# Two-block sequence model with gated linear attention, pooling, softmax attention and recurrence

A Trainium2 kernel in raw Bass, and a series of changes to it. Each change is traced through the code, then its result is given.

The sync engine streams weight units into the two slots of `raw`; the scalar engine rounds each into `whi`, GPSIMD forms the remainder `wlo`, and the tensor engine multiplies the parts into four rotating PSUM banks `acc`. The scalar and vector engines evict those banks and raise `acc_free0` to `acc_free3`, while four further banks `M` hold scores, sums and transposes. GLA heads, attention head pairs and recurrence heads run in `Fori` loops that overlap the projections of one head with the arithmetic of the previous one. SBUF buffers are placed by hand with `at`, and many share bytes across stages. Every order between engines comes from named semaphores, raised by `then_inc` and waited for through `W`.

## The inputs

The reference program's inputs, by name, type and shape:

~~~text
x: float32 [1, 512, 1024]
norm_mix: float32 [1, 1024]
w_in: float32 [1, 1024, 5664]
w_decay_up_fwd: float32 [1, 16, 512]
b_decay_fwd: float32 [1, 512]
w_decay_up_bwd: float32 [1, 16, 512]
b_decay_bwd: float32 [1, 512]
gla_norm: float32 [1, 1024]
w_branch_gla: float32 [1, 1024, 1024]
w_pool_group: float32 [1, 4, 128, 256]
pool_scale: float32 [1, 1024]
w_out: float32 [1, 1024, 1024]
norm_ffn: float32 [1, 1024]
w_ffn_in: float32 [1, 1024, 5632]
w_ffn_out: float32 [1, 2816, 1024]
norm_final: float32 [1024]
c_2: float32 [1, 1024]
w_ada_2: float32 [1, 1024, 3072]
b_ada_2: float32 [1, 3072]
norm_g_2: float32 [1, 1024]
w_in_2: float32 [1, 1024, 8192]
hgrn_onorm_g_2: float32 [1, 128]
w_branch_a_2: float32 [1, 512, 1024]
w_branch_b_2: float32 [1, 1024, 1024]
w_out_2: float32 [1, 1024, 1024]
rel_bias_2: float32 [32, 8]
hgrn_lb_2: float32 [2, 1024]
final_g_2: float32 [1024]
~~~

## The kernel

This version passes the check below. Parts that the changes do not touch are left out, as marked.

~~~python
import concourse.bass as bass
from concourse import mybir
from contextlib import ExitStack
import numpy as np
P = 128
DM = 1024
L = 512
KT = DM // P
TT = L // P
GLA_HEADS, DK, DV, CHUNK = 4, 128, 256, 64
NCH = L // CHUNK
RANK = 16
POOL_WINDOWS = (2, 4, 8, 16)
NG = len(POOL_WINDOWS)
PAD = 8
D_FF = 2816
FT = D_FF // P
A_HEADS, AE = 8, 64
AW = A_HEADS * AE
H_HEADS = 8
N_BUCKETS, MAX_DISTANCE = 32, 2048
PATTERNS = ((128, 1), (512, 4), (2048, 16))
NEG_INF = -1e30
EPS = 1e-6
LEVELS = 7
BW = 640
C_Q, C_K, C_V, C_R = 0, 512, 1024, 2048
C_LR = 3072
C_U = C_LR + 2 * RANK
C_GA = C_U + 512
C_GB = C_GA + DM
D_QA, D_KA, D_VA, D_ZA = 0, 512, 1024, 1536
D_QB, D_FB, D_IB, D_ZB = 2048, 3072, 4096, 5120
D_GA, D_GB = 6144, 7168
R_NM, R_GN, R_PS, R_NF, R_BF, R_BB, R_NG2, R_ADA = 0, 8, 16, 24, 32, 36, 40, 48
R_LB0, R_LB1, R_NFIN, R_C, R_ON, R_FG = 72, 80, 88, 96, 104, 105
U_LR, U_HEAD, U_C, U_POOL, U_BR, U_OUT = 0, 1, 17, 23, 24, 28
U_FIN, U_FOUT, U_ATT, U_HG, U_G2 = 32, 54, 70, 78, 94
U_BA, U_BB, U_OUT2, U_END = 102, 104, 108, 112
def first_tile(u):
    if u == 0:
# ... lines 42 to 53 left out
def shape_constants():
# ... lines 55 to 63 left out
    edge = np.zeros((NG, 2 * PAD), f)
    for g, w in enumerate(POOL_WINDOWS):
        for c in range(PAD):
            for side, pos in ((0, c), (1, L - PAD + c)):
# ... lines 68 to 81 left out
    return {"ident": ident, "masks": masks, "edge": edge, "hot": hot}
def build(nc, inp, out):
    f32, f32r, u8 = mybir.dt.float32, mybir.dt.float32r, mybir.dt.uint8
    ALU, ACT = mybir.AluOpType, mybir.ActivationFunctionType
    ds = bass.ds
    KB = 1024
    BASE = (nc.sbuf_base + 31) // 32 * 32
    def at(name, kb, shape, dt=f32):
        return nc.alloc_sbuf_tensor_at(name, shape, dt, offset=BASE + int(kb * KB))
    raw = at("raw", 0, [P, 2, 16 * P])
    whi = at("whi", 16, [P, 2, 16 * P], f32r)
    wlo = at("wlo", 32, [P, 2, 16 * P], f32r)
    hhi = at("hhi", 48, [P, KT, L], f32r)
    hlo = at("hlo", 64, [P, KT, L], f32r)
    xres = at("xres", 80, [P, KT, L])
    sig_ga = at("sig_ga", 80, [P, KT, L])
    S0 = 96
    ident = at("ident", S0, [P, P])
    ones = at("ones", S0 + .5, [P, P])
    vcol = at("vcol", S0 + 1, [P, P])
    masks = at("masks", S0 + 1.5, [P, LEVELS + 3, P], u8)
    mod = at("mod", S0 + 2.75, [P, 24])
    lbt = at("lbt", S0 + 3, [P, 6, 8])
    small = at("small", S0 + 3.25, [P, 32])
    edge = at("edge", S0 + 3.5, [P, NG, 2 * PAD])
    amax = at("amax", S0 + 3.75, [P, 2, TT])
    aden = at("aden", S0 + 4, [P, 2, TT])
    dec = at("dec", S0 + 4.25, [P, 2, NCH])
    relb = at("relb", S0 + 4.5, [P, A_HEADS])
    tick = at("tick", S0 + 5, [1, 1])
    A0 = 101.5
    eps_col = small[:, 0:1]
    silu_c = small[:, 8:16]
    g2_col = small[:, 16:24]
    xnat = at("xnat", A0 + 16, [P, TT, DM])
    vrow = at("vrow", A0 + 32, [P, P])
    hot = at("hot", A0 + 34, [N_BUCKETS + 1, BW])
    brow = at("brow", A0 + 37, [A_HEADS, BW])
    mask_src = at("mask_src", A0 + 88, [P, LEVELS + 3, P])
    wup = at("wup", A0 + 40, [2 * RANK, 2, L])
    nsq = at("nsq", A0, [P, 2, L])
    nacc = at("nacc", A0 + 4, [P, L])
    nrs = at("nrs", A0 + 6, [P, L])
    nht = at("nht", A0 + 8, [P, 2, L])
    b_all = at("b_all", A0, [P, 8, L])
    o_all = at("o_all", A0 + 16, [P, KT, L])
    lrT = at("lrT", A0 + 44, [2 * RANK, L])
    gq, gk = at("gq", A0 + 32, [P, L]), at("gk", A0 + 34, [P, L])
    lt = at("lt", A0 + 46, [P, 2, 2, L])
    gv = at("gv", A0 + 36, [P, TT, DV])
    gr = at("gr", A0 + 54, [P, 2, L])
    qe, ke = at("qe", A0 + 58, [P, 2, L]), at("ke", A0 + 62, [P, 2, L])
    kd = at("kd", A0 + 66, [P, 2, L])
    ex = at("ex", A0 + 70, [P, 3, L])
    kdT = at("kdT", A0 + 76, [P, 2, TT, P])
    ga_sc = at("ga_sc", A0 + 80, [P, TT, P])
    st = at("st", A0 + 82, [P, 2, NCH - 1, DV])
    rst = at("rst", A0 + 96, [P, L])
    gbm = at("gbm", A0, [P, KT, L])
# ... lines 141 to 161 left out
    apt = at("apt", A0 + 86, [P, TT, L])
    hq, hf = at("hq", A0 + 56, [P, L]), at("hf", A0 + 58, [P, L])
    hi_, hz = at("hi_", A0 + 60, [P, L]), at("hz", A0 + 62, [P, L])
    hk, hb = at("hk", A0 + 64, [P, L]), at("hb", A0 + 66, [P, L])
    hw = at("hw", A0 + 68, [P, LEVELS, L])
    hqe, hkd = at("hqe", A0 + 82, [P, L]), at("hkd", A0 + 84, [P, L])
    hkT = at("hkT", A0 + 86, [P, TT, P])
    hit = at("hit", A0 + 88, [P, TT, P])
    hsc = at("hsc", A0 + 90, [P, TT, P])
    hst = at("hst", A0 + 92, [P, TT - 1, P])
    hsq, hrs = at("hsq", A0 + 94, [P, L]), at("hrs", A0 + 96, [P, L])
    hrst = at("hrst", A0 + 98, [P, L])
    oahi = at("oahi", A0 + 88, [P, AW // P, L], f32r)
    oalo = at("oalo", A0 + 96, [P, AW // P, L], f32r)
    nhi = at("nhi", A0 + 56, [P, KT, L], f32r)
    nlo = at("nlo", A0 + 72, [P, KT, L], f32r)
    yT = at("yT", A0 + 16, [P, KT, L])
    ynat = at("ynat", A0 + 32, [P, TT, DM])
    x_dram = nc.dram_tensor("x_scratch", (P, KT * L), f32, kind="Internal").ap()
    bias_dram = nc.dram_tensor("bias_scratch", (A_HEADS, BW), f32, kind="Internal").ap()
    ctx = ExitStack()
    with ctx:
        acc = [ctx.enter_context(nc.psum_tensor(f"acc{b}", [P, L], f32)) for b in range(4)]
        M = [ctx.enter_context(nc.psum_tensor(f"mid{b}", [P, L], f32)) for b in range(4)]
        sems = {}
        def S(name):
            if name not in sems:
                sems[name] = ctx.enter_context(nc.semaphore(name))
            return sems[name]
        def W(eng, name, n):
            if isinstance(n, int) and n <= 0:
                return
            eng.wait_ge(S(name), n)
        def norm_base(n, what):
            if what in ("ht", "hi", "lo"):
                return KT * {0: 0, 1: 1, 3: 2}[n]
            return n * {"sq": KT, "acc": KT - 1}.get(what, 1)
        def cols(t, k):
            return t[:, ds(k, 1), :].rearrange("p a n -> p (a n)") if not isinstance(k, int) else t[:, k, :]
        def col(t, k):
            return t[:, ds(k, 1)] if not isinstance(k, int) else t[:, k:k + 1]
        def vtile(v):
            return v.rearrange("p (a b) -> p a b", b=P)
        def used_before(u, lin=None):
            if isinstance(u, int) and lin is None:
                return first_tile(u - 1) if u >= 2 else 0
            return lin
        def split_hi(act, u, slot, n=16 * P, lin=None):
            W(act, f"unit_in{slot}", unit_count(u, slot))
            W(act, "acc_full", used_before(u, lin))
            nc.scalar.activation(whi[:, slot, 0:n], raw[:, slot, 0:n], ACT.Copy).then_inc(S("unit_hi"), 1)
        def split_lo(pool, u, slot, n=16 * P):
            W(pool, "unit_hi", u + 1)
            nc.gpsimd.tensor_tensor(wlo[:, slot, 0:n], raw[:, slot, 0:n], whi[:, slot, 0:n].bitcast(f32),
                                    ALU.subtract).then_inc(S("unit_lo"), 1)
        def unit_count(u, slot):
            return 32 * (u // 2 + 1) if isinstance(u, int) else (u - slot) * 16 + 32
        def raw_free(sp, u):
            W(sp, "unit_lo", u - 1)
        def pe_tile(bank, slot, j, nk, ncol, xh, xl):
            for k in range(nk):
                h = whi[:, slot, k * ncol + j * P:k * ncol + (j + 1) * P]
# ... lines 224 to 238 left out
        def kview(w, c0, n):
            return w.rearrange("(k p) n -> p k n", p=P)[:, :, ds(c0, n)]
        def rawk(slot, nk, ncol, j0=0, n=None):
            return raw[:, slot, 0:nk * ncol].rearrange("p (k n) -> p k n", k=nk)[:, :, j0:j0 + (n or ncol)]
        def TL(u0, c, per=0, i=0):
            t = first_tile(u0) + c
            if isinstance(i, int):
                t += per * i
                return t % 4, t + 1, t // 4
            return t % 4, t + 1 + i * per, t // 4 + i * (per // 4)
# ... lines 249 to 252 left out
        def _(sp):
            def load(u, slot, src, nk=KT, ncol=2 * P):
                raw_free(sp, u)
                sp.dma_start(rawk(slot, nk, ncol), src).then_inc(S(f"unit_in{slot}"), 32)
            def load_pair(u, slot, w, ca, cb):
                raw_free(sp, u)
                sp.dma_start(rawk(slot, KT, 2 * P, 0, P), kview(w, ca, P)).then_inc(S(f"unit_in{slot}"), 16)
                sp.dma_start(rawk(slot, KT, 2 * P, P, P), kview(w, cb, P)).then_inc(S(f"unit_in{slot}"), 16)
# ... lines 261 to 265 left out
            def head_loads(h, u):
                load_pair(u, 1, w_in, C_Q + h * DK, C_K + h * DK)
                load(u + 1, 0, kview(w_in, C_GA + h * 256, 256))
                load(u + 2, 1, kview(w_in, C_V + h * DV, 256))
                load(u + 3, 0, kview(w_in, C_R + h * DV, 256))
            W(sp, "bias_row", 2)
            sp.dma_start(bias_dram, brow[:, :]).then_inc(S("bias_out"), 16)
            head_loads(0, 1)
            W(sp, "norm_ht", KT)
# ... lines 275 to 291 left out
            def ada_load(n, slot):
                W(sp, "ada_used", n - 1)
                sp.dma_start(ada[:, slot, :, :], kview(inp["w_ada_2"][0], n * P, P)).then_inc(S(f"ada_in{slot}"), 16)
# ... lines 295 to 309 left out
            def bias_load(i):
                W(sp, "logit", i * 8)
                W(sp, "bias_out", 16)
                sp.dma_start(abias[:, :, :], bass.AP(tensor=bias_dram.tensor, offset=i * (2 * BW),
                                                     ap=[[1, P], [BW, 2], [1, L]])).then_inc(S("bias_in"), 32)
            def att_loads(i):
                load_pair(U_ATT + i * 2, 0, w_in2, D_QA + i * P, D_KA + i * P)
                load_pair(U_ATT + 1 + i * 2, 1, w_in2, D_VA + i * P, D_ZA + i * P)
# ... lines 318 to 320 left out
            with sp.Fori(1, A_HEADS // 2) as i:
                att_loads(i)
                bias_load(i)
            with sp.Fori(0, H_HEADS) as h:
                load_pair(U_HG + h * 2, 0, w_in2, D_QB + h * P, D_FB + h * P)
                load_pair(U_HG + 1 + h * 2, 1, w_in2, D_IB + h * P, D_ZB + h * P)
# ... lines 327 to 332 left out
            for j in range(4):
                load(U_OUT2 + j, j % 2, kview(inp["w_out_2"][0], j * 256, 256))
            for t in range(TT):
                W(sp, "y_nat", 2 * (t + 1))
# ... lines 337 to 339 left out
        def _(act):
            A = nc.scalar.activation
# ... lines 342 to 355 left out
            act.dma_start(edge[:, :, :].rearrange("p g c -> p (g c)"),
                          bass.AP(tensor=e.tensor, offset=0, ap=[[0, P], [1, NG * 2 * PAD]])).then_inc(S("edge_in"), 16)
            act.dma_start(wup[0:RANK, 0, :], inp["w_decay_up_fwd"][0]).then_inc(S("wup_in"), 16)
            act.dma_start(wup[RANK:2 * RANK, 1, :], inp["w_decay_up_bwd"][0]).then_inc(S("wup_in"), 16)
            def added(u0, c):
                b, _, free = TL(u0, c)
                return f"acc_free{b}", free + 1
            def norm(n, src_ready):
                for k in range(KT):
                    W(act, *src_ready(k))
                    W(act, "norm_acc", norm_base(n, "acc") + k - 1)
                    A(nsq[:, k % 2, :], xres[:, k, :], ACT.Square).then_inc(S("norm_sq"), 1)
                W(act, "norm_sum", norm_base(n, "sum") + 1)
                A(nrs[:, :], M[3][:, :], ACT.Ln, bias=eps_col, scale=1.0 / DM).then_inc(S("norm_ln"), 1)
                W(act, "norm_ln", norm_base(n, "ln") + 1)
                A(nrs[:, :], nrs[:, :], ACT.Exp, scale=-0.5).then_inc(S("norm_rs"), 1)
# ... lines 372 to 390 left out
            for k in range(KT):
                W(act, "xT", k + 1)
                A(xres[:, k, :], M[k % 4][:, :], ACT.Copy).then_inc(S("xT_out"), 1)
            norm(0, lambda k: ("xT_out", k + 1))
            norm_hi(0)
            split_hi(act, 1, 1)
# ... lines 397 to 408 left out
            def head_evict_qk(h):
                for c, dst, sc in ((0, gq, DK ** -0.5), (1, gk, 1.0)):
                    b, full, _ = TL(U_HEAD, c, 8, h)
                    W(act, "acc_full", full)
                    W(act, "der", h * 6)
                    A(dst[:, :], acc[b][:, :], ACT.Copy, scale=sc).then_inc(S(f"acc_free{b}"), 1)
            def head_evict_ga(h):
                for c in range(2):
                    b, full, _ = TL(U_HEAD, 2 + c, 8, h)
                    W(act, "acc_full", full)
                    W(act, "x_out", 16)
                    A(cols(sig_ga, h * 2 + c), acc[b][:, :], ACT.Sigmoid).then_inc(S(f"acc_free{b}"), 1)
            def head_evict_v(h):
                for c in range(2):
                    b, full, _ = TL(U_HEAD, 4 + c, 8, h)
                    W(act, "acc_full", full)
                    A(gv[:, 2 * c:2 * c + 2, :].rearrange("p t v -> p (t v)"), acc[b][:, :], ACT.Copy)\
                        .then_inc(S(f"acc_free{b}"), 1)
            def head_evict_r(h):
                for c in range(2):
                    b, full, _ = TL(U_HEAD, 6 + c, 8, h)
                    W(act, "acc_full", full)
                    W(act, "gfin", h * 2)
                    A(gr[:, c, :], acc[b][:, :], ACT.Sigmoid).then_inc(S("r_sig"), 1)
            def derive(h):
# ... lines 434 to 443 left out
            def gla_kdT(g):
                for d in range(2):
                    W(act, "kd_tr", g * 2 + d + 1)
                    A(kdT[:, d, :, :].rearrange("p t k -> p (t k)"), M[d][:, :], ACT.Copy).then_inc(S("kdT"), 1)
            def gla_squares(g):
                for j in range(2):
                    W(act, "go", g * 2 + j + 1)
                    A(ex[:, j, :], M[j][:, :], ACT.Square).then_inc(S("gsq"), 1)
            def gla_rs(g):
                W(act, "gsum", g + 1)
                A(ex[:, 2, :], M[2][:, :], ACT.Ln, bias=eps_col, scale=1.0 / DV).then_inc(S("gln"), 1)
                W(act, "gln", g + 1)
                A(ex[:, 2, :], ex[:, 2, :], ACT.Exp, scale=-0.5).then_inc(S("grs"), 1)
            def head_split(h, j):
                v = U_HEAD + 1 + j
                split_hi(act, v + h * 4, v % 2, lin=first_tile(v - 1) + h * 8)
# ... lines 460 to 503 left out
            for g in range(NG):
                W(act, "pooled", g + 1)
                A(phi[:, g, :], upad[:, g, PAD:PAD + L], ACT.Copy).then_inc(S("p_hi"), 1)
            split_hi(act, U_BR, U_BR % 2)
            W(act, "acc_full", first_tile(U_POOL))
            for k in range(KT):
                W(act, "gfin", 2 * GLA_HEADS)
                A(hhi[:, k, :], o_all[:, k, :], ACT.Copy).then_inc(S("o_hi"), 1)
            for j in range(4):
# ... lines 513 to 517 left out
            for j in range(4):
                split_hi(act, U_OUT + j + 1, (U_OUT + j + 1) % 2)
            norm(1, lambda k: added(U_OUT, k))
            norm_hi(1)
            with act.Fori(0, FT // 2) as i:
# ... lines 523 to 531 left out
            with act.Fori(0, 4) as i:
                for j in range(4):
                    v = U_FOUT + 1 + j
                    split_hi(act, v + i * 4, v % 2, lin=first_tile(v - 1) + i * 4)
            norm(2, lambda k: added(U_FOUT, 2 * k + 1))
            norm(3, lambda k: ("x_mid", k + 1))
            W(act, "mod", 2)
            norm_hi(3, shift=True)
            def att_split(i, j):
                v = U_ATT + 1 + j
                split_hi(act, v + i * 2, v % 2, lin=first_tile(v - 1) + i * 4)
            def att_copy(i, c, dst, scale=1.0):
                b, full, _ = TL(U_ATT, c, 4, i)
                W(act, "acc_full", full)
                A(dst[:, :], acc[b][:, :], ACT.Copy, scale=scale).then_inc(S(f"acc_free{b}"), 1)
            def att_evict0(i, first=False):
                W(act, "score", i * 8)
                att_copy(i, 0, aq, AE ** -0.5)
                att_copy(i, 1, ak)
            def att_evict1(i):
                W(act, "av_tr", i)
                att_copy(i, 2, av)
                b, full, _ = TL(U_ATT, 3, 4, i)
                W(act, "acc_full", full)
                W(act, "a_out", i)
                A(az[:, :], acc[b][:, :], ACT.Sigmoid).then_inc(S("az_sig"), 1)
            def att_vt(g):
                W(act, "av_tr", g + 1)
                A(avt[:, :, :].rearrange("p t v -> p (t v)"), M[3][:, :], ACT.Copy).then_inc(S("avt"), 1)
            def att_exp(g, a):
                for q in range(TT):
                    n = (q + 1) * P
                    W(act, "amax", g * 8 + a * 4 + q + 1)
                    A(apr[:, a, q, 0:n], apr[:, a, q, 0:n], ACT.Exp, bias=amax[:, a, q:q + 1],
                      accum_out=aden[:, a, q:q + 1]).then_inc(S("aexp"), 1)
            def att_pt(g, a):
                W(act, "apv", g * 2 + a)
                for q in range(TT):
                    W(act, "a_tr", g * 8 + a * 4 + q + 1)
                    A(apt[:, 0:q + 1, q * P:(q + 1) * P], M[q % 3][:, 0:(q + 1) * P].rearrange("p (j c) -> p j c", c=P),
                      ACT.Copy).then_inc(S("apt"), 1)
# ... lines 573 to 593 left out
            def hg_split(h, j):
                v = U_HG + 1 + j
                split_hi(act, v + h * 2, v % 2, lin=first_tile(v - 1) + h * 4)
# ... lines 597 to 605 left out
            def hg_evict1(h):
# ... lines 607 to 610 left out
                W(act, "acc_full", full)
                W(act, "h_out", h)
                A(hz[:, :], acc[b][:, :], ACT.Sigmoid).then_inc(S("hz_sig"), 1)
            def hg_factors(g):
# ... lines 615 to 625 left out
            def hg_copies(g):
                W(act, "h_itr", g + 1)
                A(hit[:, :, :].rearrange("p t v -> p (t v)"), M[0][:, :], ACT.Copy).then_inc(S("h_cp"), 1)
                W(act, "h_ktr", g + 1)
                A(hkT[:, :, :].rearrange("p t k -> p (t k)"), M[1][:, :], ACT.Copy).then_inc(S("h_cp"), 1)
            def hg_square(g):
                W(act, "h_o", g + 1)
                A(hsq[:, :], M[2][:, :], ACT.Square).then_inc(S("h_sq"), 1)
            def hg_rs(g):
                W(act, "h_sum", g + 1)
                A(hrs[:, :], M[3][:, :], ACT.Ln, bias=eps_col, scale=1.0 / P).then_inc(S("h_rl"), 1)
                W(act, "h_rl", g + 1)
                A(hrs[:, :], hrs[:, :], ACT.Exp, scale=-0.5).then_inc(S("h_rs"), 1)
            W(act, "a_out", A_HEADS // 2)
            hg_split(0, 0)
            hg_evict0(0)
            hg_split(0, 1)
            hg_evict1(0)
            def hg_iteration(h, units):
                g = h - 1
                hg_factors(g)
                if units:
                    hg_split(h, 0)
                hg_copies(g)
                if units:
                    hg_evict0(h)
                    hg_split(h, 1)
                hg_square(g)
                hg_rs(g)
                if units:
                    hg_evict1(h)
            with act.Fori(1, H_HEADS) as h:
                hg_iteration(h, True)
            hg_iteration(H_HEADS, False)
            for j in range(8):
                split_hi(act, U_G2 + j + 1, (j + 1) % 2)
                for c in range(2):
                    k = 2 * j + c
                    b, full, _ = TL(U_G2, k)
                    W(act, "acc_full", full)
                    A((sga if j < 4 else sgb)[:, k % KT, :], acc[b][:, :], ACT.Sigmoid).then_inc(S(f"acc_free{b}"), 1)
            W(act, "h_out", H_HEADS)
            for k in range(AW // P):
                A(oahi[:, k, :], oa[:, k, :], ACT.Copy).then_inc(S("oa_hi"), 1)
            for k in range(KT):
                A(hhi[:, k, :], ob[:, k, :], ACT.Copy).then_inc(S("ob_hi"), 1)
            for u in range(U_BA, U_OUT2):
                split_hi(act, u + 1, (u + 1) % 2)
                if u >= U_BB:
                    for c in range(2):
                        k = 2 * (u - U_BB) + c
                        W(act, "merge2", k + 1)
                        A(nhi[:, k, :], sgb[:, k, :], ACT.Copy).then_inc(S("n_hi"), 1)
            for u in range(U_OUT2, U_END - 1):
                split_hi(act, u + 1, (u + 1) % 2)
            norm(4, lambda k: added(U_OUT2, k))
            for t in range(TT):
                for c in range(2):
                    W(act, "y_tr", 2 * t + c + 1)
                    A(ynat[:, t, c * L:(c + 1) * L], M[(2 * t + c) % 4][:, :], ACT.Copy).then_inc(S("y_nat"), 1)
        @block.vector
        def _(dve):
            V = nc.vector
            def evicted(eng, u0, c, per=0, i=0):
                b, _, free = TL(u0, c, per, i)
                W(eng, f"acc_free{b}", free + 1)
            def hold():
                V.memset(tick[:, :], 0.0)
            V.memset(ones[:, :], 1.0).then_inc(S("ones"), 1)
            V.memset(eps_col, EPS).then_inc(S("eps"), 1)
            V.memset(rst[:, :], 1.0).then_inc(S("rst"), 1)
            W(dve, "rst", 1)
            V.memset(rst[:, :].rearrange("p (n c) -> p n c", c=CHUNK)[:, :, 0], 0.0).then_inc(S("rst"), 1)
            W(dve, "vcol", 1)
            lb0, lb1 = vcol[:, R_LB0:R_LB0 + 8], vcol[:, R_LB1:R_LB1 + 8]
            V.tensor_tensor(lbt[:, 2, :], lb0, lb1, ALU.max).then_inc(S("lb_m"), 1)
            W(dve, "lb_m", 1)
            V.tensor_tensor(lbt[:, 3, :], lb0, lbt[:, 2, :], ALU.subtract).then_inc(S("lb_d"), 1)
            V.tensor_tensor(lbt[:, 4, :], lb1, lbt[:, 2, :], ALU.subtract).then_inc(S("lb_d"), 1)
            W(dve, "csig", 1)
            V.tensor_tensor(silu_c, vcol[:, R_C:R_C + KT], small[:, 24:32], ALU.mult).then_inc(S("silu_c"), 1)
            W(dve, "lb_e", 1)
            V.tensor_tensor(lbt[:, 5, :], lbt[:, 3, :], lbt[:, 4, :], ALU.add).then_inc(S("lb_s"), 1)
            W(dve, "lb_s", 1)
            V.reciprocal(lbt[:, 5, :], lbt[:, 5, :]).then_inc(S("lb_s"), 1)
            W(dve, "lb_s", 2)
            V.tensor_tensor(lbt[:, 0, :], lbt[:, 3, :], lbt[:, 5, :], ALU.mult).then_inc(S("lb"), 1)
            W(dve, "lb", 1)
            V.tensor_scalar(lbt[:, 1, :], lbt[:, 0, :], -1.0, 1.0, ALU.mult, ALU.add).then_inc(S("lb"), 1)
            def norm_sum(n):
                for k in range(1, KT):
                    W(dve, "norm_sq", norm_base(n, "sq") + k + 1)
                    W(dve, "norm_acc", norm_base(n, "acc") + k - 1)
                    V.tensor_tensor(nacc[:, :], nsq[:, 0, :] if k == 1 else nacc[:, :], nsq[:, k % 2, :], ALU.add)\
                        .then_inc(S("norm_acc"), 1)
                W(dve, "norm_rs", norm_base(n, "rs") + 1)
            def norm_split(n, g, shift=False):
# ... lines 723 to 737 left out
            norm_sum(0)
            norm_split(0, lambda k: vcol[:, R_NM + k:R_NM + k + 1])
            for i in range(8):
                W(dve, "la_abs", i + 1)
# ... lines 742 to 768 left out
            def head_r(h):
                for c in range(2):
                    b, _, _ = TL(U_HEAD, 6 + c, 8, h)
                    W(dve, "r_sig", h * 2 + c + 1)
                    V.tensor_tensor(gr[:, c, :], gr[:, c, :], acc[b][:, :], ALU.mult).then_inc(S(f"acc_free{b}"), 1)
            def gla_mask(g):
                V.memset(ga_sc[:, :, :], 0.0).then_inc(S("gmask"), 1)
                for d in range(2):
                    W(dve, "gsc", g * 2 + d + 1)
                    W(dve, "gmask", g * 3 + d + 1)
                    W(dve, "masks", 1)
                    hold()
                    m = masks[:, d:d + 1, :].to_broadcast([P, TT, P])
                    V.copy_predicated(ga_sc[:, :, :], m, M[2 + d][:, :].rearrange("p (t c) -> p t c", c=P))\
# ... lines 783 to 795 left out
                                                   ALU.mult, ALU.add).then_inc(S("gst"), 1)
            def gla_final(g):
                W(dve, "grs", g + 1)
                for j in range(2):
                    V.scalar_tensor_tensor(ex[:, j, :], M[j][:, :], col(vcol, g * 2 + (R_GN + j)), ex[:, 2, :],
                                           ALU.mult, ALU.mult).then_inc(S("gt"), 1)
                for j in range(2):
                    b, _, free = TL(U_HEAD, 6 + j, 8, g)
                    W(dve, "gt", g * 2 + j + 1)
                    W(dve, f"acc_free{b}", free + 1)
                    V.tensor_tensor(cols(o_all, g * 2 + j), ex[:, j, :], gr[:, j, :], ALU.mult)\
                        .then_inc(S("gfin"), 1)
            head_r(0)
            gla_derive(0)
            with dve.Fori(1, GLA_HEADS) as h:
                gla_mask(h - 1)
                gla_states(h - 1)
                gla_final(h - 1)
                head_r(h)
                gla_derive(h)
            g = GLA_HEADS - 1
            V.memset(upad[:, :, :], 0.0).then_inc(S("upad_zero"), 1)
            gla_mask(g)
            gla_states(g)
            gla_final(g)
            n_adds = 0
            for g, w in enumerate(POOL_WINDOWS):
                evicted(dve, U_C, g)
                W(dve, "gfin", 2 * GLA_HEADS)
                W(dve, "pool_mid", g)
                W(dve, "pool_side", g)
                W(dve, "pooled", g)
                src, n, step, flip = upad[:, g, :], L + 2 * PAD, 1, 0
                while step < w:
                    n -= step
                    dst = (ptmp, ptmp2)[flip][:, 0:n]
                    V.tensor_tensor(dst, src[:, 0:n], src[:, step:step + n], ALU.add).then_inc(S("pool_add"), 1)
                    n_adds += 1
                    W(dve, "pool_add", n_adds)
                    src, flip, step = dst, 1 - flip, step * 2
                sums = src[:, PAD - w // 2:PAD - w // 2 + L]
                edges = (ptmp, ptmp2)[flip]
                W(dve, "edge_in", 16)
                for side, c0 in ((0, 0), (1, L - PAD)):
                    V.tensor_tensor(edges[:, side * PAD:(side + 1) * PAD], sums[:, c0:c0 + PAD],
                                    edge[:, g, side * PAD:(side + 1) * PAD], ALU.mult).then_inc(S("pool_edge"), 1)
                u = upad[:, g, PAD:PAD + L]
                V.scalar_tensor_tensor(u[:, PAD:L - PAD], sums[:, PAD:L - PAD], 1.0 / w, u[:, PAD:L - PAD],
                                       ALU.mult, ALU.subtract).then_inc(S("pool_mid"), 1)
                W(dve, "pool_edge", 2 * g + 2)
                for side, c0 in ((0, 0), (1, L - PAD)):
                    V.tensor_tensor(u[:, c0:c0 + PAD], edges[:, side * PAD:(side + 1) * PAD], u[:, c0:c0 + PAD],
                                    ALU.subtract).then_inc(S("pool_side") if side == 0 else S("pooled"), 1)
            for g in range(NG):
                W(dve, "p_hi", g + 1)
                W(dve, "pool_mid", g + 1)
                W(dve, "pool_side", g + 1)
                W(dve, "pooled", g + 1)
                V.tensor_tensor(plo[:, g, :], upad[:, g, PAD:PAD + L], phi[:, g, :].bitcast(f32), ALU.subtract)\
                    .then_inc(S("p_lo"), 1)
            for k in range(KT):
                W(dve, "o_hi", k + 1)
                V.tensor_tensor(hlo[:, k, :], o_all[:, k, :], hhi[:, k, :].bitcast(f32), ALU.subtract)\
                    .then_inc(S("o_lo"), 1)
            for k in range(KT):
                b, full, free = TL(U_POOL, k)
                W(dve, "acc_full", full)
                evicted(dve, U_C, 4 + k)
                V.scalar_tensor_tensor(gbm[:, k, :], acc[b][:, :], vcol[:, R_PS + k:R_PS + k + 1], gbm[:, k, :],
                                       ALU.mult, ALU.mult).then_inc(S(f"acc_free{b}"), 1)
            for k in range(KT):
                b, full, free = TL(U_BR, k)
# ... lines 868 to 880 left out
            norm_sum(1)
            norm_split(1, lambda k: vcol[:, R_NF + k:R_NF + k + 1])
            with dve.Fori(0, FT // 2) as i:
                for j in range(2):
# ... lines 885 to 892 left out
                        .then_inc(S(f"acc_free{bu}"), 1)
                    W(dve, "f_hi", i * 2 + j + 1)
                    V.tensor_tensor(cols(alo, i * 2 + j), faa[:, j, :], cols(ahi, i * 2 + j).bitcast(f32),
                                    ALU.subtract).then_inc(S("f_lo"), 1)
            W(dve, "ada_mm", 1)
            V.tensor_tensor(mod[:, :], M[2][:, 0:24], vcol[:, R_ADA:R_ADA + 24], ALU.add).then_inc(S("mod"), 1)
            W(dve, "mod", 1)
            V.scalar_tensor_tensor(g2_col, mod[:, KT:2 * KT], 1.0, vcol[:, R_NG2:R_NG2 + KT], ALU.add, ALU.mult)\
                .then_inc(S("mod"), 1)
            with dve.Fori(0, 4) as i:
                for j in range(4):
                    b, full, _ = TL(U_FOUT, j, 4, i)
                    W(dve, "acc_full", full)
                    if j:
                        W(dve, f"acc_free{(b - 1) % 4}", TL(U_FOUT, j - 1, 4, i)[2] + 1)
                    x = cols(xres, i * 2 + j // 2)
                    V.tensor_tensor(x, x, acc[b][:, :], ALU.add).then_inc(S(f"acc_free{b}"), 1)
            norm_sum(2)
            for k in range(KT):
                V.scalar_tensor_tensor(xres[:, k, :], xres[:, k, :], vcol[:, R_NFIN + k:R_NFIN + k + 1], nrs[:, :],
                                       ALU.mult, ALU.mult).then_inc(S("x_mid"), 1)
            norm_sum(3)
            W(dve, "mod", 2)
            norm_split(3, lambda k: small[:, 16 + k:17 + k], shift=True)
            def att_logits(g, a):
                W(dve, "bias_in", g * 32 + 32)
                for q in range(TT):
                    n = (q + 1) * P
                    W(dve, "score", g * 8 + a * 4 + q + 1)
                    hold()
                    V.tensor_tensor_reduce(out=apr[:, a, q, 0:n], in0=M[q][:, 0:n], in1=abias[:, a, n - 1::-1],
                                           scale=1.0, scalar=NEG_INF, op0=ALU.add, op1=ALU.max,
                                           accum_out=amax[:, a, q:q + 1]).then_inc(S("logit"), 1)
                    W(dve, "logit", g * 8 + a * 4 + q + 1)
                    V.tensor_scalar(amax[:, a, q:q + 1], amax[:, a, q:q + 1], -1.0, None, ALU.mult)\
                        .then_inc(S("amax"), 1)
            def att_normalise(g, a):
                for q in range(TT):
                    n = (q + 1) * P
                    W(dve, "aexp", g * 8 + a * 4 + q + 1)
                    V.reciprocal(aden[:, a, q:q + 1], aden[:, a, q:q + 1]).then_inc(S("arec"), 1)
                    W(dve, "arec", g * 8 + a * 4 + q + 1)
                    V.tensor_scalar(apr[:, a, q, 0:n], apr[:, a, q, 0:n], aden[:, a, q:q + 1], None, ALU.mult)\
                        .then_inc(S("aprob"), 1)
            def att_out(g):
                W(dve, "apv", g * 2 + 2)
                b, _, free = TL(U_ATT, 3, 4, g)
                W(dve, f"acc_free{b}", free + 1)
                V.tensor_tensor(cols(oa, g), az[:, :], M[3][:, :], ALU.mult).then_inc(S("a_out"), 1)
            def att_z(i):
                b, _, _ = TL(U_ATT, 3, 4, i)
                W(dve, "az_sig", i + 1)
                V.tensor_tensor(az[:, :], az[:, :], acc[b][:, :], ALU.mult).then_inc(S(f"acc_free{b}"), 1)
            def att_head_pair(g):
                att_logits(g, 0)
                att_normalise(g, 0)
                att_logits(g, 1)
                att_normalise(g, 1)
                att_out(g)
# ... lines 952 to 959 left out
            def hg_gate(dst, sem, c, h):
                b, _, _ = TL(U_HG, c, 4, h)
                W(dve, sem, h + 1)
                V.tensor_tensor(dst[:, :], dst[:, :], acc[b][:, :], ALU.mult).then_inc(S(f"acc_free{b}"), 1)
            def hg_factors(g):
# ... lines 965 to 991 left out
                for lev in range(LEVELS):
                    half = 1 << lev
                    v3 = lambda t: t.rearrange("p (n c) -> p n c", c=2 * half)
                    ww = v3(hw[:, lev, :])
                    W(dve, "h_lex", g * 7 + lev + 1)
# ... lines 997 to 1000 left out
            def hg_mask(g):
                V.memset(hsc[:, :, :], 0.0).then_inc(S("h_mask"), 1)
                for n in range(LEVELS + 1):
                    W(dve, "h_score", g * 8 + n + 1)
                    W(dve, "h_mask", g * 9 + n + 1)
                    W(dve, "masks", 1)
                    hold()
                    lev = (LEVELS, *range(LEVELS))[n]
                    m = masks[:, 2 + lev:3 + lev, :].to_broadcast([P, TT, P])
# ... lines 1010 to 1022 left out
            def hg_final(g):
                W(dve, "h_rs", g + 1)
                V.scalar_tensor_tensor(hsq[:, :], M[2][:, :], vcol[:, R_ON:R_ON + 1], hrs[:, :], ALU.mult, ALU.mult)\
                    .then_inc(S("h_t"), 1)
                W(dve, "h_t", g + 1)
                b, _, free = TL(U_HG, 3, 4, g)
                W(dve, f"acc_free{b}", free + 1)
                V.tensor_tensor(cols(ob, g), hsq[:, :], hz[:, :], ALU.mult).then_inc(S("h_out"), 1)
            hg_gate(hq, "hq_sig", 0, 0)
            hg_gate(hz, "hz_sig", 3, 0)
            def hg_iteration(h, units):
# ... lines 1034 to 1040 left out
                if units:
                    hg_gate(hz, "hz_sig", 3, h)
            with dve.Fori(1, H_HEADS) as h:
                hg_iteration(h, True)
            hg_iteration(H_HEADS, False)
            for k in range(AW // P):
                W(dve, "oa_hi", k + 1)
# ... lines 1048 to 1069 left out
            for k in range(KT):
                b, full, _ = TL(U_OUT2, k)
                W(dve, "acc_full", full)
                V.scalar_tensor_tensor(xres[:, k, :], acc[b][:, :], mod[:, 2 * KT + k:2 * KT + k + 1], xres[:, k, :],
# ... lines 1074 to 1094 left out
        def _(pe):
            mm = nc.tensor.matmul
            def unit_ready(u):
                W(pe, "unit_lo", u + 1)
            def evicted(u0, c, per=0, i=0):
                b, _, free = TL(u0, c, per, i)
                W(pe, f"acc_free{b}", free + 1)
            def tile(u0, c, slot, j, per=0, i=0, nk=KT, ncol=2 * P, xh=hhi, xl=hlo):
                b, _, free = TL(u0, c, per, i)
                W(pe, f"acc_free{b}", free)
                pe_tile(b, slot, j, nk, ncol, xh, xl)
            def units(u0, n, xh=hhi, xl=hlo, nk=KT, ncol=2 * P, uc=None):
                per = ncol // P
                for m in range(n):
                    unit_ready(u0 + m)
                    for j in range(per):
                        tile(u0, per * m + j, (u0 + m) % 2, j, nk=nk, ncol=ncol, xh=xh, xl=xl)
            def norm(n):
                W(pe, "ones", 1)
                W(pe, "norm_acc", norm_base(n, "acc") + KT - 1)
                mm(M[3][:, :], ones[:, :], nacc[:, :], start=True, stop=True).then_inc(S("norm_sum"), 1)
# ... lines 1116 to 1132 left out
            W(pe, "xT_out", KT)
            norm(0)
            unit_ready(0)
            W(pe, "norm_lo", norm_base(0, "lo") + KT)
# ... lines 1137 to 1143 left out
            def gla_scores(g):
                for d in range(2):
                    W(pe, "der", g * 6 + 3 * d + 3)
                    if d == 0:
                        W(pe, "gfin", g * 2)
                        W(pe, "la", 8)
                    for t in range(TT):
# ... lines 1151 to 1184 left out
            def gla_sum(g):
                W(pe, "gsq", g * 2 + 2)
                mm(M[2][:, :], ones[:, :], ex[:, 0, :], start=True, stop=False)
                mm(M[2][:, :], ones[:, :], ex[:, 1, :], start=False, stop=True).then_inc(S("gsum"), 1)
            def head_tiles(h, c, j):
                tile(U_HEAD, c, (1 + c // 2) % 2, j, 8, h)
            def head_values(h, c):
                b, _, free = TL(U_HEAD, 4 + c, 8, h)
                W(pe, f"acc_free{b}", free)
                pe_values(b, 1, c, hhi, hlo)
# ... lines 1195 to 1249 left out
            def ada_tile(n, slot):
                W(pe, f"ada_in{slot}", (n - slot) * 8 + 16)
                for k in range(KT):
                    last = mm(M[2][:, ds(n, 1)], ada[:, slot, k, :], silu_c[:, k:k + 1], start=(k == 0),
                              stop=(k == KT - 1), skip_group_check=True)
                last.then_inc(S("ada_used"), 1)
            norm(1)
            W(pe, "silu_c", 1)
            W(pe, "norm_lo", norm_base(1, "lo") + KT)
# ... lines 1259 to 1272 left out
            with pe.Fori(0, 4) as i:
                for j in range(4):
                    unit_ready(i * 4 + U_FOUT + j)
                    ks = slice(j % 2 * half, (j % 2 + 1) * half)
                    tile(U_FOUT, j, j % 2, 0, 4, i, nk=half, ncol=P, xh=ahi[:, ks, :], xl=alo[:, ks, :])
            norm(2)
            norm(3)
            W(pe, "norm_lo", norm_base(3, "lo") + KT)
            def att_values(g):
                W(pe, "a_out", g)
                evicted(U_ATT, 2, 4, g)
                for t in range(TT):
                    last = nc.tensor.transpose(M[3][:, t * P:(t + 1) * P], av[:, t * P:(t + 1) * P], ident[:, :])
                last.then_inc(S("av_tr"), 1)
# ... lines 1287 to 1306 left out
            def att_pv(g, a):
                W(pe, "apt", g * 8 + a * 4 + 4)
                W(pe, "logit", g * 8 + 8)
                r = slice(a * AE, (a + 1) * AE)
                for j in range(TT):
                    last = mm(M[3][r, j * P:L], avt[:, j, r], apt[:, j, j * P:L], start=(j == 0), stop=(j == TT - 1))
                last.then_inc(S("apv"), 1)
            def att_iteration(i, with_units, attend):
                g = i - 1
# ... lines 1316 to 1340 left out
            def hg_scores(g):
                if isinstance(g, int) and g == 0:
                    W(pe, "a_out", A_HEADS // 2)
                W(pe, "h_out", g)
                W(pe, "h_rs", g)
                evicted(U_HG, 2, 4, g)
                for t in range(TT):
# ... lines 1348 to 1382 left out
            def hg_sum(g):
                W(pe, "h_sq", g + 1)
                mm(M[3][:, :], ones[:, :], hsq[:, :], start=True, stop=True).then_inc(S("h_sum"), 1)
# ... lines 1386 to 1402 left out
            hg_iteration(0, True, False)
            with pe.Fori(1, H_HEADS) as h:
                hg_iteration(h, True, True)
            hg_iteration(H_HEADS, False, True)
            units(U_G2, 8)
            W(pe, "oa_lo", AW // P)
# ... lines 1409 to 1411 left out
            W(pe, "n_lo", KT)
            units(U_OUT2, 4, nhi, nlo)
            norm(4)
            for t in range(TT):
                for c in range(2):
# ... lines 1417 to 1425 left out
_INS = ["x", "norm_mix", "w_in", "w_decay_up_fwd", "b_decay_fwd", "w_decay_up_bwd", "b_decay_bwd", "gla_norm",
# ... lines 1427 to 1429 left out
def kernel(**inputs):
# ... lines 1431 to 1436 left out
    for name, a in [(n, inputs[n]) for n in _INS] + list(shape_constants().items()):
        a = _np.ascontiguousarray(a)
        arrays[f"in_{name}_dram"] = a
        aps[name] = nc.dram_tensor(f"in_{name}_dram", a.shape, _mybir.dt.from_np(a.dtype), kind="ExternalInput").ap()
    y = nc.dram_tensor("out_0_dram", (1, L, DM), _mybir.dt.float32, kind="ExternalOutput").ap()
# ... lines 1442 to 1445 left out
~~~

## The check

Each version is built for the chip and then run in the instruction-level simulator with its race detector on. The run must end, and the outputs must be finite and agree with the reference within bounds. A version can fail by a data race (a PSUM bank conflict among them), a semaphore race, a deadlock, NaN or inf, wrong values, a read of memory that it has not written, or a refusal by the build. The simulator fills memory that was never written with NaN and refuses most reads of bytes that still belong to an earlier tile.

## Change 1, to the kernel above

~~~diff
--- before.py
+++ after.py
@@ -108,7 +108,7 @@
     aden = at("aden", S0 + 4, [P, 2, TT])
     dec = at("dec", S0 + 4.25, [P, 2, NCH])
     relb = at("relb", S0 + 4.5, [P, A_HEADS])
-    tick = at("tick", S0 + 5, [1, 1])
+    tick = at("tick", S0 + 5, [1, 8])
     A0 = 101.5
     eps_col = small[:, 0:1]
     silu_c = small[:, 8:16]
@@ -188,9 +188,12 @@
             if name not in sems:
                 sems[name] = ctx.enter_context(nc.semaphore(name))
             return sems[name]
+        STARTED = ("gfin", "a_out", "apv", "h_out", "h_rs")
         def W(eng, name, n):
             if isinstance(n, int) and n <= 0:
                 return
+            if name in STARTED:
+                n = n + 1
             eng.wait_ge(S(name), n)
         def norm_base(n, what):
             if what in ("ht", "hi", "lo"):
@@ -690,7 +693,9 @@
                 b, _, free = TL(u0, c, per, i)
                 W(eng, f"acc_free{b}", free + 1)
             def hold():
-                V.memset(tick[:, :], 0.0)
+                V.memset(tick[:, 0:1], 0.0)
+            for n, name in enumerate(STARTED):
+                V.memset(tick[:, n + 1:n + 2], 0.0).then_inc(S(name), 1)
             V.memset(ones[:, :], 1.0).then_inc(S("ones"), 1)
             V.memset(eps_col, EPS).then_inc(S("eps"), 1)
             V.memset(rst[:, :], 1.0).then_inc(S("rst"), 1)
~~~

The change widens `tick`, has the vector engine increment each of the five semaphores in `STARTED` once at its start, and makes `W` add one to every nonzero count it waits for on them. Two things are to be checked: whether every wait on those semaphores gains exactly that one, and whether the extra increments of `apv` and `h_rs` are ordered before those of the other engines.

`W` returns for a plain integer of zero or less; for the five names it otherwise executes `n = n + 1` before `eng.wait_ge(S(name), n)`. The matching supply is one `V.memset(tick[:, n + 1:n + 2], 0.0).then_inc(S(name), 1)` per name, ahead of the `ones` memset and behind no wait. `head_evict_r(h)` thus waits for 2h + 1: one start plus two from each of h calls of `gla_final`. A loop value of zero becomes 1, which the start alone meets. Each threshold keeps its meaning.

The tensor engine first raises `apv` in `att_pv`, after `W(pe, "logit", g * 8 + 8)`. Those eight counts come from `att_logits`, behind the memsets in the vector engine's strict FIFO and behind waits on other engines. `hg_rs` first raises `h_rs` behind the scalar wait on `a_out`, now 5, all five raised by the vector engine. With only one extra count, `apv` at 2g + 3 still requires 2g + 2 from `att_pv`. The starts write columns 1 to 5 of `tick`, `hold()` column 0.

Verdict: it passes the check.

Result: the version passed the check.

## Change 2, on top of change 1

~~~diff
--- before.py
+++ after.py
@@ -192,8 +192,6 @@
         def W(eng, name, n):
             if isinstance(n, int) and n <= 0:
                 return
-            if name in STARTED:
-                n = n + 1
             eng.wait_ge(S(name), n)
         def norm_base(n, what):
             if what in ("ht", "hi", "lo"):
~~~

The change removes from `W` the added one for semaphores in `STARTED`, and keeps the vector engine's starting increment of each. Two things are to be checked: whether `att_out` reads `M[3]` only after both heads' `att_pv` have counted in `apv`, and whether the wait on `h_out` in `hg_evict1` holds the write of `hz` until the previous head's `hg_final` has read it.

`att_pv` raises `apv` once per head, twice per pair, and the start adds 1. `att_out(g)` waits for 2g + 2, which is 1 + 2g + 1: only head `a = 0` of pair g need have counted when `M[3]` is read. `hg_evict1(h)` waits for `h_out` at h, reached by the start and h - 1 calls of `hg_final`, so head h - 1 may still be reading `hz`. Neither place holds.

Both stages follow the GLA heads, where `gfin` is short by the same one. `gla_final(0)` raises it twice: at `j = 0` after reading `gr[:, 0, :]`, at `j = 1` after reading `gr[:, 1, :]`. `head_evict_r(1)` waits for 2, which the start and `j = 0` already supply.

Its write of `gr[:, 1, :]` otherwise needs `acc_full` for tile 7 of head 1. That tile's bank was last used by tile 3 of the same head, freed by the scalar engine in `head_evict_ga`. Nothing orders the Sigmoid's write after the `j = 1` read, so the two race on `gr`.

Verdict: it fails with a data race.

Result: the version failed with a data race.

~~~text
RaceCondition: Single-core race (core 0)
WRITE(gr_86) without proper synchronization with prior op READ(gr_86) which is DVE instruction #97, but this WRITE is only synchronized with DVE instructions through #96.
Prior Instruction I-1960 : DVE TensorTensor out=[dt.float32@o_all_80_set:R[DVE_tmp_1965][[4096, 128], [1, 512]]] in=[dt.float32@ex_90_set+512:[[1536, 128], [1, 512]], dt.float32@gr_86_set+512:[[1024, 128], [1, 512]]] op=AluOpType.mult  update:S[gfin]++1
Current Instruction I-778 : ACT Activation wait:S[gfin]>=R[Activation_tmp_719] out=[dt.float32@gr_86_set+512:[[1024, 128], [1, 512]]] in=[dt.float32@acc0_set:[[512, 128], [1, 512]], 0, 1, 0] func=ActivationFunctionType.Sigmoid  update:S[r_sig]++1
~~~

## Change 3, to the kernel above

This one passes the check and is taken as given; later changes start from it.

~~~diff
--- before.py
+++ after.py
@@ -108,7 +108,7 @@
     aden = at("aden", S0 + 4, [P, 2, TT])
     dec = at("dec", S0 + 4.25, [P, 2, NCH])
     relb = at("relb", S0 + 4.5, [P, A_HEADS])
-    tick = at("tick", S0 + 5, [1, 1])
+    tick = at("tick", S0 + 5, [1, 8])
     A0 = 101.5
     eps_col = small[:, 0:1]
     silu_c = small[:, 8:16]
@@ -188,6 +188,7 @@
             if name not in sems:
                 sems[name] = ctx.enter_context(nc.semaphore(name))
             return sems[name]
+        STARTED = ("gfin", "a_out", "apv", "h_out", "h_rs")
         def W(eng, name, n):
             if isinstance(n, int) and n <= 0:
                 return
~~~

## Change 4, on top of change 3

~~~diff
--- before.py
+++ after.py
@@ -192,6 +192,8 @@
         def W(eng, name, n):
             if isinstance(n, int) and n <= 0:
                 return
+            if name in STARTED:
+                n = n + 1
             eng.wait_ge(S(name), n)
         def norm_base(n, what):
             if what in ("ht", "hi", "lo"):
~~~

The change makes `W` add one to every nonzero count it waits for on the five semaphores in `STARTED`. Two things are to be checked: whether `gla_final` can bring `gfin` to the count that `gla_scores` waits for without first needing that same `gla_scores`, and whether `att_pv` can bring `apv` to the count that `att_out` waits for without first needing that `att_out`.

`gla_final(g)` raises `gfin` twice, so the heads before g supply 2g. `gla_scores(g)` executes `W(pe, "gfin", g * 2)` when `d == 0`, and `W` now turns that into 2g + 1. A loop value is not a plain integer and gets past the early return, so even head 0's zero becomes 1 while `gfin` is 0; a plain 0 would return, and head 1 would then want 3 with 2 supplied.

The missing count must come from `gla_final(g)` itself. On the vector engine that stands behind `gla_mask(g)`, which waits for `gsc` at 2g + 1, the scores of `gla_scores(g)` in `M[2 + d]`. The tensor engine waits for `gfin` before it computes them. Each engine waits for the other, and the kernel stops there.

`att_pv` raises `apv` twice per pair, 2g + 2 through pair g, while `att_out(g)` now wants 2g + 3. The next count is `att_pv(g + 1, 0)`, which needs `logit` at 8g + 16 from `att_logits(g + 1, ...)`, behind `att_out(g)` on the vector engine. This second circle lies after the GLA heads, so the first is met first.

Verdict: it deadlocks.

Result: the version deadlocked.

~~~text
DeadlockException: Deadlock detected!
simulate(): machine quiescent with 7 timeline(s) still parked — deadlock:
  Core 0: PE waits for DVE, DVE waits for PE.
  The program has branches, so an instruction said to be still to come may never run.
  Core 0: PE is stuck at I-3672 (EventSemaphore, just before kernel.py:1154): gfin (Sem165) is 0 and must be >= 1. DVE I-1950 (TensorTensor, kernel.py:809) would add 1, but comes 55 instructions after I-7011, where DVE is stuck; 3 more instructions would add to it.
  Core 0: DVE is stuck at I-7011 (FusedRegOps, just before kernel.py:696): gsc (Sem217) is 0 and must be >= 1. PE I-3680 (Matmult, kernel.py:1158) would add 1, but comes 8 instructions after I-3672, where PE is stuck; 3 more instructions would add to it.
[cut]
~~~
